# A change to a kernel

A Trainium2 kernel in raw Bass. Each change is traced through the code before it is run; then its result is given, and at the end why.

## The inputs

From the reference program:

~~~python
D_MODEL = 1024
BATCH = 1
SEQ = 512
DEPTH = 1
DEC_BATCH = 1
DEC_SEQ = 32
PAST_LEN = 1024
CHUNK = 64
Q_BLOCK = 128
ML_CHUNK = CHUNK
ML_HEADS = 4
ML_DK = 128
ML_DV = 128
SC_W = 512
CONV_W = 3
DA_HEADS = 4
DA_DQK = 64
DA_DV = 2 * DA_DQK
BR_W = 512
N_BRANCH = 3
D_FF = 2816
EPS = 1e-6
SPLIT_SIZES = (ML_HEADS * ML_DK, ML_HEADS * ML_DK, ML_HEADS * ML_DV, ML_HEADS * ML_DV, ML_HEADS, ML_HEADS,
               SC_W, SC_W, SC_W,
               DA_HEADS * 2 * DA_DQK, DA_HEADS * 2 * DA_DQK, DA_HEADS * DA_DV,
               N_BRANCH * D_MODEL)
IN_WIDTH = sum(SPLIT_SIZES)
kernel_name = "hybrid_mlstm_shortconv_diffattn_stream_step"
_drawn_inputs = setup_inputs
def setup_inputs(seed: int = 0) -> dict:
    key = jax.random.key(seed)
    ks = jax.random.split(key, 24)
    nrm = jax.random.normal
    f = jnp.float32
    return {
        "x_prompt": nrm(ks[0], (BATCH, SEQ, D_MODEL), f),
        "x_sample": nrm(ks[1], (DEC_BATCH, DEC_SEQ, D_MODEL), f),
        "cache_k": nrm(ks[2], (DEPTH, DEC_BATCH, PAST_LEN, DA_HEADS, 2 * DA_DQK), f),
        "cache_v": nrm(ks[3], (DEPTH, DEC_BATCH, PAST_LEN, DA_HEADS, DA_DV), f),
        "state_C": 0.1 * nrm(ks[4], (DEPTH, DEC_BATCH, ML_HEADS, ML_DK, ML_DV), f),
        "state_n": 0.1 * nrm(ks[5], (DEPTH, DEC_BATCH, ML_HEADS, ML_DK), f),
        "state_m": 0.5 * nrm(ks[6], (DEPTH, DEC_BATCH, ML_HEADS), f),
        "state_conv": nrm(ks[7], (DEPTH, DEC_BATCH, CONV_W - 1, SC_W), f),
        "state_ffn": nrm(ks[8], (DEPTH, DEC_BATCH, CONV_W - 1, 2 * D_FF), f),
        "norm1": 1.0 + 0.02 * nrm(ks[9], (DEPTH, D_MODEL), f),
        "w_in": nrm(ks[10], (DEPTH, D_MODEL, IN_WIDTH), f) * D_MODEL ** -0.5,
        "b_if": jnp.stack([0.1 * nrm(ks[11], (DEPTH, ML_HEADS), f),
                           3.0 + 0.1 * nrm(ks[12], (DEPTH, ML_HEADS), f)], axis=1),
        "ml_norm": 1.0 + 0.02 * nrm(ks[13], (DEPTH, ML_HEADS, ML_DV), f),
        "w_sc_conv": nrm(ks[14], (DEPTH, CONV_W, SC_W), f) * CONV_W ** -0.5,
        "da_lambda": 0.1 * nrm(ks[15], (DEPTH, 4, DA_DQK), f),
        "da_norm": 1.0 + 0.02 * nrm(ks[16], (DEPTH, DA_DV), f),
        "w_branch": nrm(ks[17], (DEPTH, N_BRANCH, BR_W, D_MODEL), f) * BR_W ** -0.5,
        "w_out": nrm(ks[18], (DEPTH, D_MODEL, D_MODEL), f) * D_MODEL ** -0.5,
        "norm2": 1.0 + 0.02 * nrm(ks[19], (DEPTH, D_MODEL), f),
        "w_up": nrm(ks[20], (DEPTH, D_MODEL, 2 * D_FF), f) * D_MODEL ** -0.5,
        "w_fconv": nrm(ks[21], (DEPTH, CONV_W, 2 * D_FF), f) * CONV_W ** -0.5,
        "w_down": nrm(ks[22], (DEPTH, D_FF, D_MODEL), f) * D_FF ** -0.5,
        "norm_f": 1.0 + 0.02 * nrm(ks[23], (D_MODEL,), f),
    }
def setup_inputs(seed=0):
    import zlib
    import numpy as np
    out = dict(_drawn_inputs(seed))
    spreads = {}
    factors = {'state_n': 3.988,
     'state_m': 3.271,
     'ml_norm': 8.0,
     'da_norm': 7.165,
     'norm2': 2.753,
     'norm_f': 2.909}
    for name, (base, spread) in spreads.items():
        noise = np.random.default_rng([zlib.crc32(name.encode()), seed]).standard_normal(out[name].shape)
        drawn = base * np.exp(spread * noise) if base else spread * noise
        out[name] = __import__('jax').numpy.asarray(drawn.astype(out[name].dtype))
    for name, factor in factors.items():
        out[name] = (out[name] * factor).astype(out[name].dtype)
    return out
~~~

## The kernel

This version passes the check below. Parts that the changes do not touch are left out, as marked.

~~~python
import concourse.bass as bass
from concourse import mybir
from contextlib import ExitStack
F32 = mybir.dt.float32
F32R = mybir.dt.float32r
ALU = mybir.AluOpType
ACT = mybir.ActivationFunctionType
AX = mybir.AxisListType
P = 128
DM = 1024
KD = DM // P
TP, TS, PAST = 512, 32, 1024
S0 = TP
T = S0 + TS
HALF = T // 2
CUT = HALF - TS
TW = T + 4
TILES = [(0, P), (P, P), (2 * P, P), (3 * P, P), (S0, TS)]
H = 4
BW = 512
DFF = 2816
JF = DFF // P
JU = 2 * JF
EPS = 1e-6
# ... lines 25 to 30 left out
W_IN_AT = dict(mq=0, mk=512, mv=1024, mo=1536, sb=2056, sc=2568, sx=3080, dq=3592, dk=4104, dv=4616)
GATES_AT, BRANCH_AT = 2048, 5128
# ... lines 33 to 40 left out
def streaming_encoder_step(nc, x_prompt, x_sample, cache_k, cache_v, state_C, state_n, state_m, state_conv,
# ... lines 42 to 45 left out
    ORDER, block_of = [], {}
    def add(kind, *a):
        block_of[(kind, *a)] = len(block_of)
        ORDER.append((kind, a, block_of[(kind, *a)]))
    def unit(kind, *a):
        ORDER.append((kind, a, None))
# ... lines 52 to 173 left out
    last = pairs[-1]
# ... lines 175 to 179 left out
    for j in range(KD):
        add("wo", j)
    unit("norm", 1)
    for j in range(0, JF, 2):
        for part in range(2):
# ... lines 185 to 205 stand in the diff
        if kind == "p":
            pair, w = a
            if w in (1, 6, 7, 4):
                count["act"] += 1
# ... lines 210 to 213 left out
        elif n is not None:
            e = "dve" if kind in BY_DVE else "act"
# ... lines 216 to 222 left out
        if kind in ("tok", "tokS") and a[0][0] == "mk":
            early[0] += 1
            return (4 + early[0] % 4,)
        if kind in ("tok", "tokS", "gtr"):
# ... lines 227 to 236 left out
    for kind, a, n in ORDER:
# ... lines 238 to 249 left out
    def units_of(kind, a):
# ... lines 251 to 254 left out
        if kind == "mk":
            return [((("mk", a[0] // 2), half), 0, KQ, P * (a[0] % 2)) for half in range(2)]
        if kind == "wo":
            return [(("wo", a[0] // 2, half), 0, KQ, P * (a[0] % 2)) for half in range(2)]
        if kind == "pr":
# ... lines 260 to 267 stand in the diff
    T_MAKES, t_no = {}, {}
    for kind, a, n in ORDER:
        us = units_of(kind, a) if n is not None else []
# ... lines 271 to 288 left out
    both = [q for q in pairs if ITEMS.index((q, 0)) % NRAW + 1 == ITEMS.index((q, 1)) % NRAW]
# ... lines 290 to 305 left out
    def tmp_user(key, sem_name, value, row=None, rows=1):
        if row is None:
            row = 2 * pair_turn[0]
            pair_turn[0] ^= 1
        tmp_row[key] = row
        tmp_before[key] = [holder[r] for r in range(row, row + rows) if holder[r]]
        for r in range(row, row + rows):
            holder[r] = (sem_name, value)
    n_y = n_x = 0
    y_no = {}
    for kind, a, n in ORDER:
        if kind in ("wo", "dn"):
            r = {"wo": 1, "dn": 2}[kind]
            if a[0] < KD - 1:
# ... lines 320 to 325 stand in the diff
            q = a[0]
            if q[0] in ("mo", "sb"):
                n_y += 1
                y_no[q] = n_y
                tmp_user(q, "y_split", n_y, rows=2)
            elif q[0] == "sx":
                n_x += 1
                tmp_user(q, "x_used", n_x, rows=2)
            elif q[0] == "gt0":
                tmp_user(q, "dve_drained", drained[block_of[("pr", 0, 2 * q[1] + 1)]][1], rows=2)
# ... lines 336 to 343 left out
    with ctx:
        def sem(name):
            return ctx.enter_context(nc.semaphore(name))
# ... lines 347 to 349 left out
        def place(name, shape, at=None, dt=F32):
# ... lines 351 to 362 left out
        D = ctx.enter_context(nc.psum_tensor("D", [P, 4, 512], F32))
        X = ctx.enter_context(nc.psum_tensor("X", [P, 4, 512], F32))
# ... lines 365 to 377 left out
        ident, mean_w = ident_r[:].bitcast(F32), mean_r[:].bitcast(F32)
# ... lines 379 to 386 left out
        m_half = place("m_half", [P, 1])
# ... lines 388 to 396 left out
        ssx = place("ssx", [P, 5])
# ... lines 398 to 400 left out
        def at(offset, name, shape, dt=F32):
# ... lines 402 to 407 left out
        diag = at(36352, "diag", [P, 5, P])
# ... lines 409 to 417 left out
        row = {nm: rows_t[:, i, :] for i, nm in enumerate(("lf", "ig", "cum", "m", "u", "g", "inter", "em"))}
# ... lines 419 to 458 left out
        H_AT = A_AT
        h_h = place("h_h", [P, KD, T], H_AT, F32R)
        h_l = place("h_l", [P, KD, T], H_AT + 4 * KD * T, F32R)
        X_AT = H_AT + 8 * KD * T
        xT = place("xT", [P, KD, T], X_AT)
# ... lines 464 to 468 left out
        GG_AT = TMP_AT + 8 * TW
        g_h = place("g_h", [P, JF, T], GG_AT, F32R)
        g_l = place("g_l", [P, JF, T], GG_AT + 4 * JF * T, F32R)
        ffn_last = place("ffn_last", [P, 2, 2, JU], GG_AT + 8 * JF * T)
        assert GG_AT + 8 * JF * T + 16 * JU <= nc.sbuf_top
        ssum = {1: at(80544, "ssum1", [P, T]), 2: place("ssum2", [P, T], H_AT)}
        rstd = [tmp[:, 0, 0:T], tmp[:, 1, 0:T]]
        Y_AT = H_AT + 2 * up32(4 * T)
        fst = place("fst", [P, 2, P], Y_AT)
        cst = place("cst", [16, P], Y_AT + 1024)
        yst = place("yst", [P, 4, DM], Y_AT + 1536)
        yst_s = place("yst_s", [TS, DM], Y_AT + 1536 + 16 * DM)
# ... lines 481 to 506 left out
        S = sems
        def wait_drained(eng, n):
            e, v = drained[n]
            eng.wait_ge(S[e + "_drained"], v)
# ... lines 511 to 513 left out
        def wait_tmp_free(eng, key):
            for name, v in tmp_before[key]:
                eng.wait_ge(S[name], v)
        def tmp_of(key):
            return tmp[:, tmp_row[key], 0:T]
# ... lines 519 to 522 left out
        def banks(n):
            if len(banks_of[n]) == 1:
                return bank(banks_of[n][0])
            lo = banks_of[n][0]
            return (D if lo < 4 else X)[:, lo % 4:lo % 4 + 2, :]
        def dbuf(n):
            return banks(n)[:, :, 0:HALF]
# ... lines 530 to 532 left out
        def dst_of(pair, blk, half):
            name, jj = pair
            cols = slice(HALF * half, HALF * half + HALF)
# ... lines 536 to 543 left out
        def two(ap):
            return ap.rearrange("p (a b) -> p a b", a=2)
# ... lines 546 to 558 left out
        def whole_view(g):
            what, k0, m, c0 = UNITS[g]
# ... lines 561 to 596 left out
        def _(sp):
            for c in range(4):
                sp.dma_start(x_t[:, c, :], x_prompt[0, P * c:P * c + P, :]).then_inc(x_in[c], 16)
            def small(dst, src):
                sp.dma_start(dst, src).then_inc(S["small_in"], 16)
# ... lines 602 to 614 left out
            for i, item in enumerate(ITEMS):
                if i >= NRAW:
                    wait_item_read(sp, ITEMS[i - NRAW])
                kind, rows, width = item[0], slice(0, BW), 2 * P
                if kind in pair_no or kind[0] == "mk":
                    (name, jj), k = item
                    at_col = (BRANCH_AT + DM * int(name[2]) if name[:2] == "gt" else W_IN_AT[name]) + 2 * P * jj
                    src, rows = w_in[0], slice(BW * k, BW * k + BW)
                elif kind == "pr":
                    src, at_col = w_branch[0, item[1]], 2 * P * item[2]
                elif kind == "wo":
                    src, at_col, rows = w_out[0], 2 * P * item[1], slice(BW * item[2], BW * item[2] + BW)
                elif kind == "up":
                    src, at_col = w_up[0], DFF * item[1] + 2 * P * item[2]
                    rows = slice(BW * item[3], BW * item[3] + BW)
                else:
                    src, at_col, width = w_down[0], P * item[1], P
                    rows = slice(DM * item[2], min(DM * item[2] + DM, DFF))
                sp.dma_start(slot_of(item), src[rows, at_col:at_col + width].rearrange("(k p) f -> p k f", p=P))\
                    .then_inc(raw_in[i % NRAW], 16)
# ... lines 635 to 640 stand in the diff
            sp.wait_ge(S["out_m"], 32)
            sp.wait_ge(S["out_C"], 64)
            sp.wait_ge(S["state_out"], 64)
        @block.gpsimd
        def _(pool):
            g = nc.gpsimd
            chain = [0]
            def link(ins):
                chain[0] += 1
                ins.then_inc(S["pool_chain"], 1)
                pool.wait_ge(S["pool_chain"], chain[0])
# ... lines 652 to 654 left out
            g.memset(mean_w, 1.0 / DM).then_inc(S["const_ready"], 1)
# ... lines 656 to 658 left out
            g.memset(ssx[:], 1.0).then_inc(S["const_ready"], 1)
# ... lines 660 to 665 left out
            g.memset(m_half[:], -0.5).then_inc(S["const_ready"], 1)
            def rstd_small(x, scale, out, done):
                link(g.tensor_scalar(x, x, 1.0 / P, EPS, ALU.mult, ALU.add))
                link(g.tensor_tensor(x, x, m_half[0:x.shape[0], 0:1].to_broadcast(list(x.shape)), ALU.pow))
                g.tensor_tensor(out, x, scale, ALU.mult).then_inc(S[done], 1)
# ... lines 671 to 677 left out
            for kind, a, n in ORDER:
# ... lines 679 to 689 left out
                        g.tensor_copy(ssum[r][:], tmp_of(("sq", r, 0))).then_inc(S["sq_added"], 1)
# ... lines 691 to 695 left out
                        g.tensor_tensor(ssum[r][:], ssum[r][:], tmp_of(("sq", r, a[0])), ALU.add)\
                            .then_inc(S["sq_added"], 1)
                elif kind == "ml" and a[0] == "kw":
                    u, c = a[1], ML_ORDER[a[1]]
                    L = TILES[c][1]
# ... lines 701 to 753 left out
                elif kind == "at" and a[0] == "yc":
# ... lines 755 to 757 left out
                    if u == 0:
                        src = y_tmp[:, 0, :].rearrange("p (h t) -> p h t", h=H)
                        yh, yl = yc_h[:, :, S0:T], yc_l[:, :, S0:T]
# ... lines 761 to 763 left out
                    link(g.tensor_copy(yh, src))
                    g.tensor_tensor(yl, src, yh.bitcast(F32), ALU.subtract).then_inc(S["yc_split"], 1)
                elif kind == "left" and a[0] == 3:
                    pool.wait_ge(S["al_ready"], LEFT_AT[S4])
                    g.memset(mv_tok[:, :, :, P:P + 1], 1.0).then_inc(S["const_ready"], 1)
                    pool.wait_ge(S["const_ready"], 7)
# ... lines 770 to 778 stand in the diff
                    m = up_index[a]
                    buf = ups[m % 2]
                    wait_drained(pool, n)
# ... lines 782 to 799 left out
        def _(act):
            sc = nc.scalar
            chain = [0]
            def link(ins):
                chain[0] += 1
                ins.then_inc(S["act_chain"], 1)
                act.wait_ge(S["act_chain"], chain[0])
            act.dma_start(x_s[0:TS, :], x_sample[0]).then_inc(S["xs_in"], 16)
            act.wait_ge(S["const_ready"], 6)
            sc.activation(kap[:], m_half[:], ACT.Square)
            for i, c in enumerate(X_ORDER):
                L = TILES[c][1]
# ... lines 812 to 814 left out
                sc.activation(tmp[0:L].rearrange("p a b -> p (a b)")[:, 0:DM],
                              x_t[:, c, :] if c < 4 else x_s[0:TS, :], ACT.Square, accum_out=ssx[0:L, c:c + 1]).then_inc(S["sq_x"], 1)
# ... lines 817 to 824 left out
            def split(g):
# ... lines 826 to 833 left out
                else:
                    sc.activation(split_view(w_h, g), whole_view(g), ACT.Copy).then_inc(S["wh_ready"], 1)
# ... lines 836 to 839 left out
            def high_g(j):
                act.wait_ge(S["g_ready"], j + 1)
                sc.activation(g_h[:, j, :], acc[0][:, j % 2, 0:T], ACT.Copy).then_inc(S["gh_ready"], 1)
            def square_block(r, j, n):
                wait_drained(act, n)
                wait_tmp_free(act, ("sq", r, j))
                sc.activation(tmp_of(("sq", r, j)), xT[:, j, :], ACT.Square).then_inc(S["sq_done"], 1)
            for kind, a, n in ORDER:
# ... lines 848 to 851 left out
                if kind == "rstd" or (kind == "norm" and a[0] == 1):
                    if kind == "rstd":
                        act.wait_ge(S["dense_done"], n + 1)
                        r, src, done = 0, banks(n), "act_drained"
# ... lines 856 to 859 left out
                    sc.activation(rstd[r][:, S0:T], src[:, 1, 0:TS], ACT.Copy, scale=float(DM)).then_inc(S[done], 1)
# ... lines 861 to 863 left out
                elif kind == "wo":
                    j = a[0]
                    wait_drained(act, n)
                    sc.activation(h_h[:, j, :], xT[:, j, :], ACT.Copy, scale=vec[:, KD + j:KD + j + 1])\
                        .then_inc(S["hh_act"], 1)
# ... lines 869 to 874 stand in the diff
                        act.wait_ge(S["f_ready"], j + 1)
                        sc.activation(left_of(a_h, j), two(f_x[:, j, :]), ACT.Copy).then_inc(S["ah_ready"], 1)
                        if j in (0, KQ - 1):
# ... lines 878 to 880 left out
                elif kind == "left":
# ... lines 882 to 887 left out
                    elif a[0] == 3:
                        act.wait_ge(S["dense_done"], block_of[("mk", 3)] + 1)
                        high_left(S4)
                elif kind == "if":
                    act.wait_ge(S["dense_done"], n + 1)
# ... lines 893 to 896 left out
                elif kind == "mk":
                    act.wait_ge(S["dense_done"], n + 1)
                    sc.activation(two(mkT[:, a[0], :]), dbuf(n), ACT.Copy, scale=P ** -0.5)\
                        .then_inc(S["act_drained"], 1)
                elif kind in ("tok", "tokS"):
                    name, j = a[0]
                    src = banks(n)
                    act.wait_ge(S["dense_done"], n + 1)
                    if kind == "tokS":
                        if name == "dk":
                            dst = k_out[0:TS, 4, :].rearrange("p (h d) -> p h d", h=2)
                        else:
                            dst = {"mk": mk_tok, "mv": mv_tok, "dv": dv_tok}[name][0:TS, 4, 2 * j:2 * j + 2, 0:P]
                        sc.activation(dst, src[0:TS, 0:2 * P].rearrange("p (h d) -> p h d", h=2), ACT.Copy)\
                            .then_inc(S["act_drained"], 1)
                    else:
                        if name == "dk":
                            if j == 2:
                                act.wait_ge(S["out_k"], 32)
                            dst = k_out[:, 0:4, P * (j % 2):P * (j % 2) + P]
# ... lines 917 to 931 stand in the diff
                    act.wait_ge(S["dense_done"], n + 1)
                    f_before = {("mv", 1): ("mv", 0), ("dv", 0): ("mv", 1), ("dv", 1): ("dv", 0)}.get(q)
                    if f_before:
                        i = (f_before[0], 2 * f_before[1])
                        last = {1: ("tok", i), 6: ("tok", (i[0], i[1] + 1))}.get(w, ("tokS", f_before))
                        act.wait_ge(S["dense_done"], block_of[last] + 1)
# ... lines 938 to 943 left out
                    if w == 1 and q == ("sc", 0):
                        act.wait_ge(S["dense_done"], block_of[("pr", 0, KD - 1)] + 1)
                    sc.activation(dst_of(q, blk, half), chain_bank(q, w), ACT.Copy, scale=scale_of(q))\
                        .then_inc(S["act_drained"], 1)
                elif kind == "post" and a[1] == "tanh":
                    wait_pair(act, a[0])
                    sc.activation(tmp_pair(a[0]), tmp_pair(a[0]), ACT.Tanh, scale=0.5).then_inc(S["tanh_done"], 1)
# ... lines 951 to 965 left out
                elif kind == "pr" and a == (2, 5):
                    act.wait_ge(S["dense_done"], n_of(pairs[-1], 3) + 1)
                    act.dma_start(xT[:], x_spill).then_inc(S["x_back"], 16)
                elif kind == "rows" and a[0] == 0:
                    wait_drained(act, block_of[("if",)])
# ... lines 971 to 986 left out
                elif kind == "ml" and a[0] in ("w", "sq", "hm"):
                    sub, u = a
                    c = ML_ORDER[u]
                    col, L = TILES[c]
# ... lines 991 to 1000 left out
                    elif sub == "sq":
                        act.wait_ge(S["ml_rd"], u + 1)
                        for h in range(H):
                            last = sc.activation(ml_junk[0:L, P * h:P * h + P],
                                                 X[0:L, h // 2, 129 * (h % 2):129 * (h % 2) + P], ACT.Square,
                                                 scale=rden[0:L, h:h + 1], accum_out=ssq[0:L, h:h + 1])
                        last.then_inc(S["ml_ssq"], 1)
                    else:
                        act.wait_ge(S["ml_ht"], u + 1)
                        for h in range(H):
                            last = sc.activation(mqT[:, h, col:col + L], X[:, 3, P * h:P * h + L], ACT.Copy,
                                                 scale=vec[:, 36 + h:37 + h])
# ... lines 1013 to 1090 left out
        def _(dve):
            v = nc.vector
            chain = [0]
            def link(ins):
                chain[0] += 1
                ins.then_inc(S["dve_chain"], 1)
                dve.wait_ge(S["dve_chain"], chain[0])
            def split(g):
# ... lines 1099 to 1101 left out
                if g == 0:
                    dve.wait_ge(S["gates_zeroed"], 1)
                    for at_col, col in ((0, 0), (32, H)):
                        cols = slice(at_col, at_col + H)
# ... lines 1106 to 1148 left out
            for kind, a, n in ORDER:
                B = banks(n) if n is not None and kind != "p" else None
# ... lines 1151 to 1159 left out
                elif kind == "lam":
                    dve.wait_ge(S["vec_ready"], 1)
                    n, B = block_of[("small",)], banks(block_of[("small",)])
# ... lines 1163 to 1174 left out
                elif kind == "xT":
                    dve.wait_ge(S["dense_done"], n + 1)
                    c, (col, L) = a[0], TILES[a[0]]
                    for what in ("copy", "diag") if c != X_ORDER[-1] else ("diag", "copy"):
                        if what == "copy":
                            v.tensor_copy(xT0[:, :, col:col + L].rearrange("p (a j) t -> p a j t", a=2),
                                          B.rearrange("p a (j t) -> p a j t", j=4)[:, :, :, 0:L])\
                                .then_inc(S["dve_drained"], 1)
                        else:
                            dve.wait_ge(S["rs_x"], X_ORDER.index(c) + 1)
                            v.tensor_scalar(diag[0:L, c, 0:L], ident[0:L, 0:L], ssx[0:L, c:c + 1], None, ALU.mult)\
                                .then_inc(S["diag_ready"], 1)
                elif kind == "norm" and a[0] == 0:
                    wait_drained(dve, block_of[("rstd",)])
# ... lines 1189 to 1193 left out
                    for j in range(KD):
                        v.scalar_tensor_tensor(out=f_x[:, j, :], in0=xT0[:, j, :], scalar=vec[:, j:j + 1],
                                               in1=rstd[0], op0=ALU.mult, op1=ALU.mult).then_inc(S["f_ready"], 1)
# ... lines 1197 to 1203 left out
                elif kind == "left":
# ... lines 1205 to 1216 left out
                        low_left(S1)
                        dve.wait_ge(S["s_ready"], 4)
                        low_left(S2)
                    elif a[0] == 2:
# ... lines 1221 to 1259 stand in the diff
                    wait_drained(dve, n_of(q, {2: 1, 3: 6}.get(w, 7)))
                    out, src = dst_of(q, *{2: (0, 0), 3: (1, 0)}.get(w, (1, 1))), chain_bank(q, w if w in (2, 3) else 5)
                    v.scalar_tensor_tensor(out=out, in0=src, scalar=scale_of(q), in1=out, op0=ALU.mult, op1=ALU.add)\
                        .then_inc(S["dve_drained"], 1)
                elif kind == "rows" and a[0] == 0:
                    wait_drained(dve, block_of[("xT", X_ORDER[-1])])
                    link(v.memset(row["em"], 1.0))
                    for col, _ in TILES:
                        last = v.memset(row["em"][:, col:col + 1], 0.0)
                    last.then_inc(S["rows_dve"], 1)
                elif kind == "rows" and a[0] == 1:
                    dve.wait_ge(S["rows_act"], 1)
                    wait_drained(dve, block_of[("if",)])
# ... lines 1273 to 1283 left out
                    v.tensor_tensor(row["u"], row["cum"], row["m"], ALU.subtract).then_inc(S["rows_dve"], 1)
# ... lines 1285 to 1288 left out
                elif kind == "gtr":
                    dve.wait_ge(S["dense_done"], n + 1)
# ... lines 1291 to 1293 left out
                    last.then_inc(S["dve_drained"], 1)
                elif kind == "ml" and a[0] in ("qi", "pt", "rd", "c", "hn"):
                    sub, u = a
                    c = ML_ORDER[u]
                    col, L = TILES[c]
# ... lines 1299 to 1433 left out
                elif kind == "up":
# ... lines 1435 to 1438 left out
                    dve.wait_ge(S["dense_done"], n + 1)
# ... lines 1440 to 1446 left out
                    last.then_inc(S["dve_drained"], 1)
# ... lines 1448 to 1450 left out
                    v.scalar_tensor_tensor(out=ac, in0=u[:, 0:T + 2], scalar=fcw[:, 0, jj:jj + 1], in1=ac,
                                           op0=ALU.mult, op1=ALU.add).then_inc(S["conv_done"], 1)
                    if part == 1:
                        s = acc[0][:, j % 2, :]
                        dve.wait_ge(S["th_ready"], j + 1)
                        v.scalar_tensor_tensor(out=s[:, 0:T + 2], in0=tmp[:, tmp_row[("up", j)], 0:T + 2],
                                               scalar=1.0, in1=s[:, 0:T + 2], op0=ALU.add, op1=ALU.mult)\
# ... lines 1458 to 1460 left out
                        v.tensor_tensor(s[:, 0:TP], s[:, 0:TP], ac[:, 0:TP], ALU.mult)
                        v.tensor_tensor(s[:, S0:T], s[:, TP + 2:T + 2], ac[:, TP + 2:T + 2], ALU.mult)\
                            .then_inc(S["g_ready"], 1)
                elif kind == "state":
                    dve.wait_ge(S["dense_done"], n + 1)
                    v.tensor_copy(fst[0:2 * JU], B[0:2 * JU, 0, 0:2 * P].rearrange("p (g f) -> p g f", g=2))\
                        .then_inc(S["cst_ready"], 1)
                    v.tensor_copy(cst[:], B[0:16, 1, 0:P]).then_inc(S["cst_ready"], 1)
                    v.memset(kap[:], 0.0).then_inc(S["dve_drained"], 1)
# ... lines 1470 to 1476 stand in the diff
                    pe.wait_ge(S["wl_ready"], g + 1)
                    wh, wl = split_view(w_h, g), split_view(w_l, g)
                    for only in ((0, 1),) if halves is None else ((h,) for h in halves):
                        for k in range(UNITS[g][2]):
                            if wait_k:
# ... lines 1482 to 1488 stand in the diff
                    last.then_inc(S["dense_done" if g == us[-1] else "part_used"], 1)
            def plain_product(n, wait_k=None):
                kx = 0
                for g in units(n):
# ... lines 1493 to 1503 left out
                    last.then_inc(S["dense_done" if g == units(n)[-1] else "part_used"], 1)
            def gates_and_first_key(n_if, n_mk):
# ... lines 1506 to 1512 left out
                for kx in range(KD + 1):
                    if kx < KD:
# ... lines 1515 to 1518 left out
                        if kx == KD - 1:
                            last.then_inc(S["dense_done"], 1)
                    if kx:
# ... lines 1522 to 1524 left out
                        if kx % KQ == 0:
                            last.then_inc(S["dense_done" if kx == KD else "part_used"], 1)
# ... lines 1527 to 1543 left out
            def mean_square(r, part, out):
                pe.wait_ge(S[("sq_added", "sq_done")[part]], (KD - 1 + part) * r)
                src = tmp_of(("sq", r, KD - 1)) if part else ssum[r][:]
                for c, (col, L) in enumerate(TILES):
                    last = t.matmul(out[0:L, c:c + 1], src[:, col:col + L], mean_w[:, 0:1], start=True, stop=True)
                last.then_inc(S["norm_mm"], 1)
            def spread_rstd(out, before, tiles):
                for i, c in enumerate(tiles):
                    L = TILES[c][1]
                    pe.wait_ge(S["diag_ready"], before + i + 1)
# ... lines 1554 to 1562 left out
            for kind, a, n in ORDER:
# ... lines 1564 to 1566 left out
                B = banks(n) if n is not None and kind != "p" else None
                if kind == "small":
# ... lines 1569 to 1572 left out
                    t.transpose(B[:, 1, 66:132], small_c[0:66, 1, :], ident[0:66, 0:66])\
                        .then_inc(S["dense_done"], 1)
                elif kind == "xT":
# ... lines 1576 to 1579 left out
                    src = x_t[:, c, :] if c < 4 else x_s[0:TS, :]
                    for j in range(KD):
                        last = t.transpose(B[:, j // 4, P * (j % 4):P * (j % 4) + L], src[:, P * j:P * j + P],
                                           ident[0:L, 0:L])
                    last.then_inc(S["dense_done"], 1)
                    turn_over((0, 0, 0, 1, 0)[X_ORDER.index(c)])
                elif kind == "rstd":
                    turn_over(3)
                    spread_rstd(B, 0, X_ORDER).then_inc(S["dense_done"], 1)
# ... lines 1589 to 1600 stand in the diff
                    plain_product(n)
                elif kind == "p":
                    strassen_product(n, *a)
                elif kind == "pr":
# ... lines 1605 to 1610 left out
                    product(n, (ya_h, yb_h, yc_h)[br], (ya_l, yb_l, yc_l)[br], halves=pr_banks[("pr", br, j)][1])
                elif kind == "wo":
                    product(n, mg_h, mg_l, (lambda k: pe.wait_ge(S["merged_split"], k + 1)) if a[0] == 0 else None)
                elif kind == "up":
                    product(n, h_h, h_l, wait_h() if a == (0, 0) else None)
                    if a == (0, 0):
# ... lines 1617 to 1622 stand in the diff
                        if name == "mk":
                            wait_drained(pe, block_of[("mk", j)])
                        else:
                            wait_pair(pe, (name, j // 2))
                        for c in range(4):
                            last = t.transpose(B[:, P * c:P * c + P], src_tok(name, j)[:, P * c:P * c + P], ident[:])
                    else:
                        for i in range(2):
                            last = t.transpose(B[0:TS, P * i:P * i + P], src_tok(name, 2 * j + i)[:, S0:T], ident[:])
                    last.then_inc(S["dense_done"], 1)
                elif kind == "gtr":
# ... lines 1634 to 1637 left out
                    last.then_inc(S["dense_done"], 1)
                elif kind == "ml" and a[0] in ("lw", "s", "n", "h"):
                    sub, u = a
                    c = ML_ORDER[u]
                    col, L = TILES[c]
# ... lines 1643 to 1722 left out
                elif kind == "at" and a[0] in ("s", "t", "o", "y"):
# ... lines 1724 to 1755 left out
                    elif sub == "o":
                        pe.wait_ge(S["at_wt"], u + 1)
                        if u == 0:
                            pe.wait_ge(S["cv_in"], 16)
                            wait_drained(pe, block_of[("tokS", ("dv", 1))])
# ... lines 1761 to 1772 left out
                    else:
                        pe.wait_ge(S["at_on"], u + 1)
                        pe.wait_ge(S["at_wt"], min(u + 2, 17))
                        t.transpose(X[:, 2, 0:P], on[:, u % 2, :], ident[:]).then_inc(S["at_ot"], 1)
                elif kind == "state":
                    pe.wait_ge(S["hist_ready"], JU)
                    for s in range(2):
                        t.transpose(B[0:2 * JU, 0, P * s:P * s + P], ffn_last[:, s].rearrange("p r j -> p (r j)"),
# ... lines 1781 to 1794 stand in the diff
_OUTS = [(1, TP, DM), (1, TS, DM),
         (1, 1, TP, 4, 128), (1, 1, TP, 4, 128), (1, 1, 4, 128, 128), (1, 1, 4, 128), (1, 1, 4), (1, 1, 2, 512),
         (1, 1, 2, 2 * DFF),
         (1, 1, TS, 4, 128), (1, 1, TS, 4, 128), (1, 1, 4, 128, 128), (1, 1, 4, 128), (1, 1, 4), (1, 1, 2, 512),
# ... lines 1799 to 1809 left out
    for i, shape in enumerate(_OUTS):
# ... lines 1811 to 1814 left out
~~~

## The check

Each version is built for the chip and then run in the instruction-level simulator with its race detector on. The run must end, and the outputs must be finite and agree with the reference within bounds. A version can fail by a data race, a semaphore race, a deadlock, NaN or inf, wrong values, a read of memory that it has not written, or a refusal by the build. The simulator fills memory that was never written with NaN and refuses most reads of bytes that still belong to an earlier tile.

## Change 1, to the kernel above

~~~diff
--- before.py
+++ after.py
@@ -185,21 +185,35 @@
             add("up", j, part)
             add("up", j + 1, part)
     unit("last_g")
-    for j in range(KD):
+    for j in range(KD - 2):
         add("dn", j)
         if j == 1:
             add("state")
         if j >= 1:
             unit("yT", j - 1)
-    unit("mean")
-    unit("yT", KD - 1)
-    unit("norm", 2)
-    unit("scale")
+    add("dnh", KD - 2, 0)
+    unit("yT", KD - 3)
+    add("dnh", KD - 1, 0)
+    unit("yTh", KD - 2, 0)
+    add("dnh", KD - 2, 1)
+    unit("mean", 0)
+    unit("yTh", KD - 1, 0)
+    unit("scale", 0)
+    add("dnh", KD - 1, 1)
+    unit("yTh", KD - 2, 1)
+    unit("mean", 1)
+    unit("yTh", KD - 1, 1)
+    unit("mean", 2)
+    unit("scale", 1)
+    y_event = {("yTh", KD - 2, 0): KD - 2, ("yTh", KD - 1, 0): KD - 1, ("yTh", KD - 2, 1): KD, ("yTh", KD - 1, 1): KD + 1}
+    y_event.update({("yT", j): j for j in range(KD - 2)})
+    HALF_TILES = ((0, 1), (2, 3, 4))
+    half_no = {(KD - 2, 0): 1, (KD - 1, 0): 2, (KD - 2, 1): 3, (KD - 1, 1): 4}
     up_index = {a: m for m, a in enumerate(a for kind, a, _ in ORDER if kind == "up")}
     j_of, part_of = [a[0] for a in up_index], [a[1] for a in up_index]
     def n_of(pair, w):
         return block_of[("p", pair, w)]
-    BY_DVE = {"small", "xT", "gtr", "pr", "wo", "up", "dn", "state"}
+    BY_DVE = {"small", "xT", "gtr", "pr", "wo", "up", "dn", "dnh", "state"}
     drained, count = {}, {"act": 0, "dve": 0}
     merged_at = {q: max(n_of(q, 5), n_of(q, 7)) for q in pairs}
     for kind, a, n in ORDER:
@@ -260,8 +274,9 @@
             return [(("pr", a[0], a[1] // 2), 0, KQ, P * (a[1] % 2))]
         if kind == "up":
             return [(("up", a[1], a[0] // 2, half), 0, KQ, P * (a[0] % 2)) for half in range(2)]
-        if kind == "dn":
-            return [(("dn", a[0], third), k, m, 0) for third, k, m in ((0, 0, 4), (0, 4, 4), (1, 0, 4), (1, 4, 4),
+        if kind in ("dn", "dnh"):
+            again = (1,) if kind == "dnh" and a[1] else ()
+            return [(("dn", a[0], third, *again), k, m, 0) for third, k, m in ((0, 0, 4), (0, 4, 4), (1, 0, 4), (1, 4, 4),
                                                                       (2, 0, 3), (2, 3, 3))]
         return []
     UNITS, ITEMS, first_unit, unit_used, n_used, item_last = [], [], {}, [], 0, {}
@@ -320,6 +335,8 @@
                 tmp_user(("sq", r, a[0]), "sq_added", (KD - 1) * (r - 1) + a[0] + 1, row=a[0] % 2)
             else:
                 tmp_user(("sq", r, a[0]), "norm_mm", 2 * r, row=a[0] % 2)
+        elif kind == "dnh" and a[1] == 0:
+            tmp_user(("sq", 2, a[0]), "norm_mm", 4, row=a[0] % 2)
         elif kind == "norm" and a[0] == 1:
             tmp_user(("rstd", 1), "dve_drained", drained[block_of[("up", JF - 1, 1)]][1], row=1)
         elif kind == "p" and a[1] == 1:
@@ -635,6 +652,8 @@
             for c in range(3):
                 sp.wait_ge(S["y_dve"], c + 1)
                 sp.dma_start(y_p[0, P * c:P * c + P, :], yst[:, c, :]).then_inc(S["y_out"], 16)
+            sp.wait_ge(S["y_dve"], 4)
+            sp.dma_start(y_s[0], yst_s[0:TS, :]).then_inc(S["y_out"], 16)
             sp.wait_ge(S["y_out"], 5 * 16)
             sp.wait_ge(S["out_k"], 64)
             sp.wait_ge(S["out_v"], 64)
@@ -770,9 +789,13 @@
                     g.memset(ui_r[64:P].bitcast(F32), 0.0).then_inc(S["ui_zeroed"], 1)
                     pool.wait_ge(S["ui_zeroed"], 1)
                 elif kind == "norm" and a[0]:
-                    pool.wait_ge(S["rs_sum"], a[0])
+                    pool.wait_ge(S["rs_sum"], 1)
                     g.tensor_tensor(ssx[:], ssx[:], m_half[:].to_broadcast([P, 5]), ALU.pow)\
                         .then_inc(S["rs_ready"], 1)
+                elif kind == "mean" and a[0] != 1:
+                    pool.wait_ge(S["rs_sum"], 2 + a[0] // 2)
+                    s = ssx[:, 0:2] if a[0] == 0 else ssx[:, 2:5]
+                    g.tensor_tensor(s, s, m_half[:].to_broadcast(list(s.shape)), ALU.pow).then_inc(S["rs_ready"], 1)
                 elif kind == "up":
                     j, part = a
                     jj = j + JF * part
@@ -869,6 +892,11 @@
                     square_block(1, j, n)
                 elif kind == "dn":
                     square_block(2, a[0], n)
+                elif kind == "dnh":
+                    j, cols = a[0], slice(HALF * a[1], HALF * a[1] + HALF)
+                    wait_drained(act, n)
+                    wait_tmp_free(act, ("sq", 2, j))
+                    sc.activation(tmp_of(("sq", 2, j))[:, cols], xT[:, j, cols], ACT.Square).then_inc(S["sq_done"], 1)
                 elif kind == "norm" and a[0] == 0:
                     split(0)
                     for j in range(KD):
@@ -917,15 +945,12 @@
                         else:
                             dst = {"mk": mk_tok, "mv": mv_tok, "dv": dv_tok}[name][:, 0:4, j, 0:P]
                         sc.activation(dst, src.rearrange("p (c f) -> p c f", c=4), ACT.Copy).then_inc(S["act_drained"], 1)
-                elif kind == "scale":
-                    act.wait_ge(S["rs_ready"], 2)
-                    act.wait_ge(S["y_copied"], KD)
+                elif kind == "scale" and a[0] == 1:
+                    act.wait_ge(S["rs_ready"], 3)
+                    act.wait_ge(S["y_copied"], KD + 2)
                     sc.activation(yst[:, 3, :], yst[:, 3, :], ACT.Copy, scale=ssx[:, 3:4]).then_inc(S["y_act"], 1)
                     act.wait_ge(S["y_act"], 1)
                     act.dma_start(y_p[0, 3 * P:4 * P, :], yst[:, 3, :]).then_inc(S["y_out"], 16)
-                    sc.activation(yst_s[0:TS], yst_s[0:TS], ACT.Copy, scale=ssx[0:TS, 4:5]).then_inc(S["y_act"], 1)
-                    act.wait_ge(S["y_act"], 2)
-                    act.dma_start(y_s[0], yst_s[0:TS, :]).then_inc(S["y_out"], 16)
                 elif kind == "p" and a[1] in (1, 6, 7, 4):
                     q, w = a
                     blk, half = {1: (0, 0), 6: (1, 0), 7: (1, 1), 4: (0, 1)}[w]
@@ -1221,39 +1246,57 @@
                         low_left(S3)
                     else:
                         low_left(S4)
-                elif kind in ("norm", "mean"):
-                    r = 2 if kind == "mean" else a[0]
-                    M = X[:, 0:2] if r == 1 else dbuf(block_of[("dn", KD - 2)])
-                    if kind == "mean" or r == 1:
-                        dve.wait_ge(S["norm_mm"], 2 * r - 1)
-                        v.tensor_scalar(ssx[:, 0:4], M[:, 0, 0:4], EPS, None, ALU.add)
-                        link(v.tensor_scalar(ssx[0:TS, 4:5], M[0:TS, 0, 4:5], EPS, None, ALU.add))
-                    if kind == "norm":
-                        dve.wait_ge(S["norm_mm"], 2 * r)
-                        v.tensor_tensor(ssx[:, 0:4], ssx[:, 0:4], M[:, 1, 0:4], ALU.add)
-                        v.tensor_tensor(ssx[0:TS, 4:5], ssx[0:TS, 4:5], M[0:TS, 1, 4:5], ALU.add)\
-                            .then_inc(S["rs_sum"], 1)
-                    if r == 1:
-                        dve.wait_ge(S["rs_ready"], 1)
-                        for c, (_, L) in enumerate(TILES):
-                            v.tensor_scalar(diag[0:L, c, 0:L], ident[0:L, 0:L], ssx[0:L, c:c + 1], None, ALU.mult)\
-                                .then_inc(S["diag_ready"], 1)
+                elif kind == "norm":
+                    M = X[:, 0:2]
+                    dve.wait_ge(S["norm_mm"], 1)
+                    v.tensor_scalar(ssx[:, 0:4], M[:, 0, 0:4], EPS, None, ALU.add)
+                    link(v.tensor_scalar(ssx[0:TS, 4:5], M[0:TS, 0, 4:5], EPS, None, ALU.add))
+                    dve.wait_ge(S["norm_mm"], 2)
+                    v.tensor_tensor(ssx[:, 0:4], ssx[:, 0:4], M[:, 1, 0:4], ALU.add)
+                    v.tensor_tensor(ssx[0:TS, 4:5], ssx[0:TS, 4:5], M[0:TS, 1, 4:5], ALU.add)\
+                        .then_inc(S["rs_sum"], 1)
+                    dve.wait_ge(S["rs_ready"], 1)
+                    for c, (_, L) in enumerate(TILES):
+                        v.tensor_scalar(diag[0:L, c, 0:L], ident[0:L, 0:L], ssx[0:L, c:c + 1], None, ALU.mult)\
+                            .then_inc(S["diag_ready"], 1)
+                elif kind == "mean" and a[0] == 0:
+                    dve.wait_ge(S["norm_mm"], 3)
+                    v.tensor_scalar(ssx[:, 0:2], D[:, 1, 0:2], EPS, None, ALU.add).then_inc(S["rs_sum"], 1)
+                elif kind == "mean" and a[0] == 1:
+                    dve.wait_ge(S["norm_mm"], 4)
+                    v.tensor_scalar(ssx[:, 2:4], D[:, 3, 2:4], EPS, None, ALU.add)
+                    link(v.tensor_scalar(ssx[0:TS, 4:5], D[0:TS, 3, 4:5], EPS, None, ALU.add))
+                elif kind == "mean":
+                    dve.wait_ge(S["norm_mm"], 5)
+                    v.tensor_tensor(ssx[:, 2:4], ssx[:, 2:4], D[:, 3, 7:9], ALU.add)
+                    v.tensor_tensor(ssx[0:TS, 4:5], ssx[0:TS, 4:5], D[0:TS, 3, 9:10], ALU.add).then_inc(S["rs_sum"], 1)
                 elif kind == "scale":
-                    dve.wait_ge(S["rs_ready"], 2)
-                    dve.wait_ge(S["y_copied"], KD)
-                    for c in range(3):
+                    dve.wait_ge(S["rs_ready"], 2 + a[0])
+                    dve.wait_ge(S["y_copied"], KD + 2 * a[0])
+                    for c in (0, 1) if a[0] == 0 else (2,):
                         v.tensor_scalar(yst[:, c, :], yst[:, c, :], ssx[:, c:c + 1], None, ALU.mult)\
                             .then_inc(S["y_dve"], 1)
-                elif kind == "yT":
+                    if a[0]:
+                        v.tensor_scalar(yst_s[0:TS], yst_s[0:TS], ssx[0:TS, 4:5], None, ALU.mult).then_inc(S["y_dve"], 1)
+                elif kind in ("yT", "yTh"):
                     j, x = a[0], 2 * (a[0] % 2)
-                    dve.wait_ge(S["y_tr"], j + 1)
+                    dve.wait_ge(S["y_tr"], y_event[(kind, *a)] + 1)
                     if j == 0:
                         dve.wait_ge(S["norm_f_in"], 16)
                     w = norm_f_t[:, P * j:P * j + P]
-                    v.tensor_tensor(yst[:, :, P * j:P * j + P], X[:, x, :].rearrange("p (c f) -> p c f", c=4),
-                                    w.unsqueeze(1).to_broadcast([P, 4, P]), ALU.mult)
-                    v.tensor_tensor(yst_s[0:TS, P * j:P * j + P], X[0:TS, x + 1, 0:P], w[0:TS], ALU.mult)\
-                        .then_inc(S["y_copied"], 1)
+                    tiles = range(5) if kind == "yT" else HALF_TILES[a[1]]
+                    c0, c1 = tiles[0], min(tiles[-1] + 1, 4)
+                    last = v.tensor_tensor(yst[:, c0:c1, P * j:P * j + P],
+                                           X[:, x, P * c0:P * c1].rearrange("p (c f) -> p c f", f=P),
+                                           w.unsqueeze(1).to_broadcast([P, c1 - c0, P]), ALU.mult)
+                    if 4 in tiles:
+                        last = v.tensor_tensor(yst_s[0:TS, P * j:P * j + P], X[0:TS, x + 1, 0:P], w[0:TS], ALU.mult)
+                    last.then_inc(S["y_copied"], 1)
+                elif kind == "dnh":
+                    dve.wait_ge(S["dense_done"], n + 1)
+                    o = two(xT[:, a[0], :])[:, a[1], :]
+                    v.scalar_tensor_tensor(out=o, in0=B[:, 0, 0:HALF], scalar=0.5, in1=o, op0=ALU.mult, op1=ALU.add)\
+                        .then_inc(S["dve_drained"], 1)
                 elif kind == "p" and (a[1] in (2, 3) or n == merged_at[a[0]]):
                     q, w = a
                     dve.wait_ge(S["dense_done"], n + 1)
@@ -1470,7 +1513,7 @@
         @block.tensor
         def _(pe):
             t = nc.tensor
-            def product(n, x_h, x_l, wait_k=None, halves=None):
+            def product(n, x_h, x_l, wait_k=None, halves=None, at_bank=None):
                 us, kx = units(n), 0
                 kall = sum(UNITS[g][2] for g in us)
                 for g in us:
@@ -1482,7 +1525,7 @@
                                 wait_k(kx + k)
                             for i, (w, x) in enumerate(((wh, x_h), (wh, x_l), (wl, x_h))):
                                 for half in only:
-                                    last = t.matmul(banks(n)[:, half, 0:HALF], w[:, k, :],
+                                    last = t.matmul(banks(n)[:, half if at_bank is None else at_bank, 0:HALF], w[:, k, :],
                                                     x[:, kx + k, HALF * half:HALF * half + HALF],
                                                     start=kx + k == 0 and i == 0, stop=kx + k == kall - 1 and i == 2)
                     kx += UNITS[g][2]
@@ -1589,12 +1632,18 @@
                     for m in waits_of[block_of[("if",)]]:
                         wait_drained(pe, m)
                     turn_over(9, banks(block_of[("if",)])[:, 0, :])
-                elif kind == "norm":
-                    if a[0] == 2:
-                        mean_square(2, 1, banks(block_of[("dn", KD - 2)])[:, 1, 0:5])
                 elif kind == "mean":
-                    wait_drained(pe, block_of[("dn", KD - 2)])
-                    mean_square(2, 0, banks(block_of[("dn", KD - 2)])[:, 0, 0:5])
+                    pe.wait_ge(S["sq_added"], KD - 1 + KD - 2)
+                    pe.wait_ge(S["sq_done"], KD + KD - 2 + 2 + (a[0] + 1 if a[0] else 0) - (a[0] > 0))
+                    out = D[:, 1 if a[0] == 0 else 3, :]
+                    for c in HALF_TILES[min(a[0], 1)]:
+                        col, L = TILES[c]
+                        for i in ((0, 1, 2), (0, 1), (2,))[a[0]]:
+                            source = (ssum[2][:], tmp_of(("sq", 2, KD - 2)), tmp_of(("sq", 2, KD - 1)))[i]
+                            at_col = c + 5 * (a[0] // 2)
+                            last = t.matmul(out[0:L, at_col:at_col + 1], source[:, col:col + L], mean_w[:, 0:1],
+                                            start=i in (0, 2 * (a[0] // 2)), stop=i == (2, 1, 2)[a[0]])
+                    last.then_inc(S["norm_mm"], 1)
                 elif kind == "mk" and a[0] == 0:
                     gates_and_first_key(block_of[("if",)], n)
                 elif kind == "mk":
@@ -1617,6 +1666,8 @@
                         spread_rstd(X[:, 2:4, :], 5, range(5)).then_inc(S["rstd_mm"], 1)
                 elif kind == "dn":
                     product(n, g_h, g_l, (lambda k: pe.wait_ge(S["gl_ready"], k + 1)) if a[0] == 0 else None)
+                elif kind == "dnh":
+                    product(n, g_h, g_l, halves=(a[1],), at_bank=0)
                 elif kind in ("tok", "tokS"):
                     name, j = a[0]
                     if kind == "tok":
@@ -1781,14 +1832,16 @@
                                     ident[:])
                     t.transpose(B[0:16, 1, 0:P], conv_last[:].rearrange("p s r j -> p (s r j)"), ident[:])\
                         .then_inc(S["dense_done"], 1)
-                elif kind == "yT":
-                    j, x = a[0], 2 * (a[0] % 2)
-                    wait_drained(pe, block_of[("dn", j)])
-                    if j >= 2:
-                        pe.wait_ge(S["y_copied"], j - 1)
-                    for c in range(4):
-                        t.transpose(X[:, x, P * c:P * c + P], xT[:, j, P * c:P * c + P], ident[:])
-                    t.transpose(X[0:TS, x + 1, 0:P], xT[:, j, S0:T], ident[:]).then_inc(S["y_tr"], 1)
+                elif kind in ("yT", "yTh"):
+                    j, x, e = a[0], 2 * (a[0] % 2), y_event[(kind, *a)]
+                    wait_drained(pe, block_of[("dn" if kind == "yT" else "dnh", *a)])
+                    if e >= 2:
+                        pe.wait_ge(S["y_copied"], e - 1)
+                    for c in range(5) if kind == "yT" else HALF_TILES[a[1]]:
+                        col, L = TILES[c]
+                        last = t.transpose(X[:, x, P * c:P * c + P] if c < 4 else X[0:TS, x + 1, 0:P],
+                                           xT[:, j, col:col + L], ident[:])
+                    last.then_inc(S["y_tr"], 1)
 _INS = ["x_prompt", "x_sample", "cache_k", "cache_v", "state_C", "state_n", "state_m", "state_conv", "state_ffn",
         "norm1", "w_in", "b_if", "ml_norm", "w_sc_conv", "da_lambda", "da_norm", "w_branch", "w_out", "norm2",
         "w_up", "w_fconv", "w_down", "norm_f"]
~~~

### Trace

1. Hunks in order.
 - ORDER: `dn` stops at j=5. Four `dnh` blocks follow (6,0), (7,0), (6,1), (7,1), with `yTh`, `mean` 0..2 and `scale` 0..1. New tables are `y_event`, `HALF_TILES` and `half_no`. `BY_DVE` gains `dnh`.
 - `units_of`: `dnh` reloads w_down under a distinct item name for the second half.
 - `tmp_user` for `dnh`: tmp row 0 for j=6, row 1 for j=7.
 - SP: a fourth `y_dve` wait, then the `y_s` store.
 - Pool: pow on `ssx[:, 0:2]`, then on `ssx[:, 2:5]`.
 - ACT: half squares; `yst_s` scaling removed.
 - DVE: means from D banks 1 and 3, split scales, `yTh`, `dnh` drain.
 - PE: `at_bank=0`, three mean groups, half products, half transposes.

2. Event order after dn5: yT4, dnh(6,0), yT5, dnh(7,0), yTh(6,0), dnh(6,1), mean 0, yTh(7,0), scale 0, dnh(7,1), yTh(6,1), mean 1, yTh(7,1), mean 2, scale 1. Events are numbered 0..9 in that order: yTh(6,0)=6, (7,0)=7, (6,1)=8, (7,1)=9. PE waits `y_copied` >= e-1, which means event e-2 was copied. The X pair alternates 0,2 with j: events 6,7,8,9 use x=0,2,0,2. Each reuse is therefore two events back and covered.

3. Do the tiles fit the halves? Tiles 0,1 are columns 0..255, inside half 0 (0..271). Tile 2 is 256..383 and straddles 272. It is transposed and averaged only with half 1, after `wait_drained` on `dnh(j,1)`, and DVE drained `dnh(j,0)` earlier. DVE reads `X[:, x, 0:256]`, then `256:512`: c0=2, c1=min(5,4)=4. With `range(5)` it reads 0:512. The shapes agree.

4. `sq_added`: 7 in round one, 6 from dn0..dn5, total 13. PE waits 7+6=13. `sq_done`: 8+6=14, then 15..18 for the four halves. PE waits 16 for mean 0, 10+6+2-1=17 for mean 1, and 16+3-1=18 for mean 2. Each count matches the squares read. tmp row 0 waits `sq_added` 12 and row 1 waits 13, the same rows' last users. ACT writes columns 272.. while PE reads 0..255, so the bytes are disjoint.

5. `norm_mm` is 2 after norm 1, then 3, 4, 5, and DVE waits 3, 4, 5. `rs_sum`: 1, 2, 3. Pool waits 1, 2+0=2, 2+1=3. `rs_ready`: 1, 2, 3; `scale` waits 2+a[0], ACT waits 3. `y_copied` waits are 8 and 10. No cycle appears: scale 0 on DVE needs only Pool, and Pool needs only DVE's mean 0. `y_dve` reaches 4. `y_out` is 3+1 on SP and 1 on ACT, which equals 5*16.

6. Is the arithmetic of the mean right? Mean 0 per tile: i=0 starts, i=2 stops. Mean 1: i=0 starts, i=1 stops. Mean 2: i=2 starts and stops, in columns 7,8,9. DVE adds `D[:, 3, 7:9]` and `9:10` to values it took from columns 2:4 and 4:5. EPS is added once. A start clears written bits over bank 3 but not data, and the earlier column groups are complete by then, so the sums are kept. `link` orders the read of `ssx` in mean 2 behind mean 1's writes.

7. Are D banks 1 and 3 free? The allocation lines are left out. If `dnh` uses the D pairs as `dn` presumably does, `at_bank=0` puts the products in D0 and D2. The last two-bank users, dn4 and dn5, are drained before `sq_done` 14, and mean 0 waits 16. The products then run beside DVE reads of D1 in other banks, which the Trainium skill's page "PSUM — Partial Sum Buffer" permits.

8. Means 1 and 2 both write D bank 3, and between them DVE reads bank 3. What holds PE's mean 2 behind DVE's mean 1 reads `v.tensor_scalar(ssx[:, 2:4], D[:, 3, 2:4], ...)` and `D[0:TS, 3, 4:5]`? DVE's order is dnh(7,1) drain, yTh(6,1) copies (increment `y_copied` to 9), mean 1 reads (increment only `dve_chain`), yTh(7,1), mean 2. PE after mean 1 does two things:
 - yTh(7,1), e=9: `wait_drained` of dnh(7,1), which is before those reads; `y_copied` >= 8, which is event 7, also before them.
 - mean 2: `sq_added` >= 13, long met; `sq_done` >= 18, from ACT, which waited for the dnh(7,1) drain and not for those reads.
 None of the four waits implies that mean 1's reads have finished. The reads come at least two operations after the drain that releases both PE and ACT.

9. Can they overlap in time? From the dnh(7,1) drain, ACT's half square of 272 columns takes roughly 0.4 us, and PE makes its three transposes meanwhile. DVE first makes two PSUM-source copies of 256 and 128 elements, several tenths of a microsecond, and then reads D3. PE's mean 2 matmuls arrive at about the same time, so nothing in the timing keeps them apart either.

10. The columns differ (2..4 against 7..9), but the partitions are the same. The Trainium skill's PSUM page says a TensorE write and a VectorE read on one bank and quadrant collide even on disjoint columns, and asks for guarding by bank. The replaced code put its two parts in `M[:, 0]` and `M[:, 1]`, separate banks, and so never needed this wait.

11. Remaining places. The in-place pow on `ssx[:, 2:5]` covers column 4 rows 32.., which hold positive values from the memset and the earlier pow. Pool's `ssx[:, 0:2]` and DVE's mean 1 columns do not overlap. Store of `yst[:, 0:2]` runs beside DVE writes to `yst[:, 2:4]`, disjoint. SP's last branch reads `item[1]`, `item[2]`, so the four-part name loads the same rows. The views and split schedule for the repeated items are left out.

12. Weighing: counts, values and release chains close. The one open pair is PE's mean 2 write against DVE's mean 1 read in D bank 3, with no wait between them. The forecast is a PSUM bank conflict reported as a race. The remaining doubt is whether the detector counts disjoint columns of one bank.

Verdict before the run: it fails with a data race (chance of passing: 25 in 100).

### Result

The version failed with a data race.

~~~text
PsumBankConflict: PSUM bank conflict (core 0): DVE READ(D) and the earlier PE WRITE(D) both use PSUM bank 3, partitions 0-31, and nothing orders them: the earlier instruction is PE instruction #7525 and engine DVE is only synchronized with PE instructions through #7520.
Prior Instruction I-15704 :  PE Matmult out=[dt.float32@D_set+1544:[[2048, 128], [1, 1]]] in=[dt.float32@mean_w_58_set:[[128, 128], [1, 1]], dt.float32@tmp_85_set+932:[[2192, 128], [1, 128]]] start_tensor_calc=True stop_tensor_calc=True tile_size=(128, 128) tile_position=(0, 0) 
Current Instruction I-7009 : DVE TensorScalarPtr wait:S[norm_mm]>=4 out=[dt.float32@ssx_84_set+2:[[5, 128], [1, 2]]] in=[dt.float32@D_set+1538:[[2048, 128], [1, 2]], 0.000001] op0=AluOpType.add reverse0=False op1=AluOpType.bypass reverse1=False apply_transpose=False is_tensor_scalar_addr=False is_scalar_tensor_tensor=False is_tensor_tensor_scan=False negate_second_output=False 
~~~

## Trying a fix

Steps 8 to 10 found this fault. PE's matmul at D+1544 is bank 3, column 8, from `mean` 2; DVE's read at D+1538, after `norm_mm` >= 4, is column 2, from `mean` 1. DVE is synchronized only through PE #7520, short of #7525. The repair moves `mean` 2 to bank 1.

~~~diff
--- before.py
+++ after.py
@@ -1269,6 +1269,6 @@
                 elif kind == "mean":
                     dve.wait_ge(S["norm_mm"], 5)
-                    v.tensor_tensor(ssx[:, 2:4], ssx[:, 2:4], D[:, 3, 7:9], ALU.add)
-                    v.tensor_tensor(ssx[0:TS, 4:5], ssx[0:TS, 4:5], D[0:TS, 3, 9:10], ALU.add).then_inc(S["rs_sum"], 1)
+                    v.tensor_tensor(ssx[:, 2:4], ssx[:, 2:4], D[:, 1, 7:9], ALU.add)
+                    v.tensor_tensor(ssx[0:TS, 4:5], ssx[0:TS, 4:5], D[0:TS, 1, 9:10], ALU.add).then_inc(S["rs_sum"], 1)
                 elif kind == "scale":
                     dve.wait_ge(S["rs_ready"], 2 + a[0])
@@ -1636,5 +1636,5 @@
                     pe.wait_ge(S["sq_added"], KD - 1 + KD - 2)
                     pe.wait_ge(S["sq_done"], KD + KD - 2 + 2 + (a[0] + 1 if a[0] else 0) - (a[0] > 0))
-                    out = D[:, 1 if a[0] == 0 else 3, :]
+                    out = D[:, 3 if a[0] == 1 else 1, :]
                     for c in HALF_TILES[min(a[0], 1)]:
                         col, L = TILES[c]
~~~

Bank 3 then has no PE write after `mean` 1. Bank 1's earlier reader is DVE's `mean` 0, which precedes the copy of `yTh` (7,0); PE waits for that copy through `y_copied` >= 8 before its last transposes and `mean` 2. DVE reads the new sums after `norm_mm` 5. No count changes. The remaining risk is a likely pair placement in left-out lines, or a second fault in the final scaling and stores. Chance of passing: 86 in 100.

The patched version passed the check.

The run confirms that the printed overlap in bank 3 is gone and that nothing behind it fails in the simulator; the patched version was not run on a chip. The patch cures the fault with a bank that an existing wait already guards, so it adds no wait and gives up no part of the change. That the `dnh` products stay off bank 1 rests on left-out allocation lines, as the forecast says.

## Why change 1 failed

The rule comes from the Trainium skill's page "PSUM — Partial Sum Buffer": TensorE and VectorE are kept apart by bank and quadrant, so a later group in other columns still has to wait for the read of the earlier one. The old code was protected by separate banks, `M[:, 0, ...]` and `M[:, 1, ...]`. On a chip, overlap would raise `PSUM_COLLISION` and can corrupt the read, by the same page; whether these two overlap there is not run.

The trace in hindsight. The forecast was right, and so was its cause. Step 8 decided it by listing PE's four waits after mean 1, none of which implies DVE's read; step 10 supplied the bank rule. The counts in steps 4 and 5 hold when recounted: `sq_done` 16, 17, 18; `sq_added` 13; `norm_mm` 3, 4, 5; `y_copied` 8 and 10; five stores on `y_out`. The result settles the doubt in step 12: disjoint columns of one bank do count. Step 7 rests on left-out bank allocation ("presumably"), and step 11 leaves the split schedule unseen; the patched version supports both only in the simulator. Step 9's timing is an estimate and was not needed.

To carry over. When successive PSUM results share a bank and a quadrant, even in different columns, check that the later TensorE write waits for the other engine's read of the earlier result, not only that the reader waits for its producer.
